# A change to a kernel

A Trainium2 kernel in raw Bass. Each change is traced through the code before it is run; then its result is given, and at the end why.

## The inputs

From the reference program:

~~~python
D_MODEL = 1024
BATCH = 1
SEQ = 128
DEPTH = 2
DEC_BATCH = 1
DEC_SEQ = 1024
PAST_LEN = 128
GRID_W = 64
N_EVEN = (DEPTH + 1) // 2
N_ODD = DEPTH // 2
EPS = 1e-6
NEG = -1e30
CONV_W = 4
D_RNN = D_MODEL // 2
RG_BLOCKS = 8
RG_BLOCK = D_RNN // RG_BLOCKS
RG_C = 8.0
N_HEADS = 8
N_KV = 2
HEAD_DIM = 64
Q_GROUP = N_HEADS // N_KV
WINDOW = 128
ATT_BLOCK = 128
ROPE_AXIS = HEAD_DIM // 2
ROPE_BASE = 10000.0
EVEN_SPLIT = [D_RNN, 2 * D_RNN, 2 * D_RNN + N_HEADS * HEAD_DIM, 2 * D_RNN + (N_HEADS + N_KV) * HEAD_DIM]
EVEN_IN = 2 * D_RNN + (N_HEADS + 2 * N_KV) * HEAD_DIM
EVEN_OUT = D_RNN + N_HEADS * HEAD_DIM
DN_HEADS = 8
DN_DK = 128
DN_DV = 128
DN_CHUNK = 64
DN_HK = DN_HEADS * DN_DK
DN_HV = DN_HEADS * DN_DV
DN_QKV = 2 * DN_HK + DN_HV
ODD_IN = DN_QKV + DN_HV + 4 * DN_HEADS
D_FF = -(-8 * D_MODEL // (3 * 256)) * 256
kernel_name = "hybrid_flow_prefix_rglru_swa_gdn_step"
~~~

The reference program's inputs, by name, type and shape:

~~~text
x_prompt: float32 [1, 128, 1024]
x_sample: float32 [1, 1024, 1024]
c: float32 [1, 1024]
cache_attn_k: float32 [1, 1, 128, 2, 64]
cache_attn_v: float32 [1, 1, 128, 2, 64]
state_rglru: float32 [1, 1, 2, 512]
state_delta: float32 [1, 1, 2, 8, 128, 128]
c_ctx: float32 [1024]
w_mod: float32 [2, 1024, 6144]
b_mod: float32 [2, 6144]
g_mix: float32 [2, 1024]
g_ffn: float32 [2, 1024]
g_final: float32 [1024]
w_in_even: float32 [1, 1024, 1792]
conv_rg: float32 [1, 4, 512]
conv_rg_b: float32 [1, 512]
rg_wa: float32 [1, 2, 8, 64, 64]
rg_ba: float32 [1, 2, 512]
rg_wx: float32 [1, 2, 8, 64, 64]
rg_bx: float32 [1, 2, 512]
rg_lam: float32 [1, 2, 512]
attn_sink: float32 [1, 8]
w_out_even: float32 [1, 1024, 1024]
w_in_odd: float32 [1, 1024, 4128]
conv_dn: float32 [1, 4, 3072]
dn_a_log: float32 [1, 2, 8]
dn_dt_bias: float32 [1, 2, 8]
dn_o_norm: float32 [1, 128]
w_out_odd: float32 [1, 1024, 1024]
w_gu: float32 [2, 1024, 5632]
w_down: float32 [2, 2816, 1024]
~~~

## The kernel

This version passes the check below. Parts that the changes do not touch are left out, as marked.

~~~python
from contextlib import ExitStack
import numpy as np
import concourse.bass as bass
from concourse import mybir
F32 = mybir.dt.float32
F32R = mybir.dt.float32r
BF16 = mybir.dt.bfloat16
ACT = mybir.ActivationFunctionType
ALU = mybir.AluOpType
AX = mybir.AxisListType
ds = bass.ds
P = 128
D = 1024
KC = D // P
TP = 128
TL = 1024
T = TP + TL
NT = T // P
TW = 384
TT = T // TW
EPS = 1e-6
NEG = -1e30
RG_CH = 4
RG_C = 8.0
HD = 64
HEADS = 8
# ... lines 27 to 29 left out
FF_CH = 22
FF_G = FF_CH // 2
# ... lines 32 to 34 left out
FFN_PANELS = 6 * FF_G
# ... lines 36 to 42 left out
class Count:
    def __init__(self, nc, ctx, name):
        self.sem = ctx.enter_context(nc.semaphore(name))
        self.base = 0
    def wait(self, eng, n):
        eng.wait_ge(self.sem, n + self.base)
class Trunk:
    def __init__(self, nc, ctx, I, O):
        self.nc, self.I, self.O = nc, I, O
        self.top = (nc.sbuf_base + 31) // 32 * 32
        def sb(name, shape, dt=F32):
            t = self.at(name, shape, dt, self.top)
            self.top = (self.top + self.size(shape, dt) + 31) // 32 * 32
            return t
        self.psum = ctx.enter_context(nc.psum_tensor("psum", [P, 8, 512], F32))
        self.mod = sb("mod", [P, 96, 2])
        self.gain = sb("gain", [P, 5, KC])
        self.ones = sb("ones", [P, P])
# ... lines 61 to 66 stand in the diff
        self.wl = [sb(f"panel_low{i}", [P, 1024], F32R) for i in range(2)]
        self.h_at = self.top
        self.hh = sb("h_high", [P, KC, T], F32R)
        self.hl = sb("h_low", [P, KC, T], F32R)
        self.x_at = self.top
        self.x = sb("x", [P, KC, T])
        self.rest = self.top
        self.hi_chunk = self.h_at
        self.lo_chunk = self.h_at + 4 * KC * T
        def count(name):
            return Count(nc, ctx, name)
        self.raw_full = [count(f"raw_full{i}") for i in range(2)]
        self.split_high = count("split_high")
        self.split_low = count("split_low")
        self.panel_used = count("panel_used")
# ... lines 82 to 87 stand in the diff
        self.normed, self.normed_pool = count("normed"), count("normed_pool")
        self.high_ready = count("high_ready")
        self.low_ready = count("low_ready")
        self.low_pool = count("low_pool")
        self.shifted, self.high_pool = count("shifted"), count("high_pool")
        self.set_free = count("set_free")
        self.gate_ready = count("gate_ready")
# ... lines 95 to 97 left out
        self.added = count("added")
        self.down_full = count("down_full")
        self.mod_full = [count(f"mod_full{i}") for i in range(2)]
        self.mod_step = count("mod_step")
        self.rows_full, self.rows_ready = count("cond_rows_full"), count("cond_rows_ready")
    def at(self, name, shape, dt, offset):
        return self.nc.alloc_sbuf_tensor_at(name, shape, dt, offset=offset)
    @staticmethod
    def size(shape, dt=F32):
# ... lines 107 to 112 left out
        def sb(name, shape, dt=F32):
            t = self.at(f"{stage}_{name}", shape, dt, where[0])
            where[0] = (where[0] + self.size(shape, dt) + 31) // 32 * 32
            assert where[0] <= end, (stage, name, where[0] - end)
            return t
# ... lines 118 to 123 left out
        p0 = self.p0
# ... lines 125 to 129 left out
    def act_split(self, act, p, buf):
        act.wait_ge(self.raw_full[buf].sem, (p + (2 - buf)) * 8)
        if not (isinstance(p, int) and p < 2):
            act.wait_ge(self.panel_used.sem, p - 1)
        act.activation(self.wh[buf][:], self.raw[buf][:], ACT.Copy).then_inc(self.split_high.sem, 1)
# ... lines 135 to 139 left out
        p0, n = self.p0 + done, n - done
# ... lines 141 to 147 left out
FIRST_MOD = 8
MOD_LAYER = 24
class Mod:
    def __init__(self, s, name, offset, pairs=2):
        self.rows = s.at(f"{name}_cond_rows", [P, 2, D], F32, offset)
        self.panels = [s.at(f"{name}_mod_panels{i}", [P, 2, D], F32, offset + 8192 * (i + 1))
                       for i in range(pairs)]
def sp_mod(s, sp, m, g, par):
    if not (isinstance(g, int) and g < FIRST_MOD + 2):
        sp.wait_ge(s.mod_step.sem, 5 * g - 6)
    sp.dma_start(m.panels[par][:], s.I["wmod"][ds(2 * g, 2)].rearrange("a p n -> p a n")
                 ).then_inc(s.mod_full[par].sem, 16)
def dve_mod(s, dve, panels, rows, g):
    for a in range(2):
        for m in range(2):
            n = 2 * a + m
            if n or not isinstance(g, int) or g > 0:
                dve.wait_ge(s.mod_step.sem, 5 * g + n)
            s.nc.vector.tensor_tensor_reduce(
                out=s.psum[:, 6:8, :], in0=panels[:, a, :].rearrange("p (b w) -> p b w", b=2),
                in1=rows[:, m, :].rearrange("p (b w) -> p b w", b=2), scale=1.0, scalar=0.0,
                op0=ALU.mult, op1=ALU.add, accum_out=s.acc[:, a, m:m + 1]).then_inc(s.mod_step.sem, 1)
    dve.wait_ge(s.mod_step.sem, 5 * g + 4)
    to = s.mod[:, ds(2 * g, 2), :]
    dve.tensor_tensor(to, to, s.acc[:], ALU.add).then_inc(s.mod_step.sem, 1)
def dve_mod_ring(s, dve, m, g, par):
# ... lines 174 to 205 stand in the diff
        act.activation(std[0:n, :], s.psum[0:n, self.BANKS[0], 0:TW], ACT.Sqrt, bias=s.eps[0:n, 0:1]
                       ).then_inc(s.std_ready.sem, 1)
    def inverse(self, dve, std):
        s, n = self.s, self.ROWS * TT
        s.std_ready.wait(dve, 1)
        dve.reciprocal(std[0:n, :], std[0:n, :]).then_inc(s.rstd_ready.sem, 1)
    def spread(self, pe, std):
        s = self.s
        s.rstd_ready.wait(pe, 1)
        for t in range(TT):
            rows = slice(self.ROWS * t, self.ROWS * (t + 1))
            pe.matmul(s.psum[:, self.BANKS[t], 0:TW], s.ones[rows, :], std[rows, :], start=True, stop=True
                      ).then_inc(s.mean_ready.sem, 1)
    def scale_back(self, act, rstd, t):
        s = self.s
        s.mean_ready.wait(act, t + 2)
# ... lines 222 to 228 stand in the diff
        self.s, self.layer, self.which = s, layer, which
        shift, scale = (SH1, SC1) if which == 0 else (SH2, SC2)
        self.squares = squares
        self.sh = (layer * 6 + shift) * 8
        self.sc = (layer * 6 + scale) * 8
        sb = s.placer(f"norm{layer}{which}", s.rest, s.rest + 46080)
        self.std = [sb(f"std{i}", [P, TW]) for i in range(TT)]
        self.rstd = [sb(f"rstd{i}", [P, TW]) for i in range(TT)]
# ... lines 237 to 247 left out
    def act(self, act):
        s = self.s
        self.squares.root(act, self.std[0])
        for t in range(TT):
            self.squares.scale_back(act, self.rstd[t], t)
        mine, pools = self.dves(), len(self.POOL)
        def high(t, n):
            c = mine[n]
            s.normed.wait(act, t * len(mine) + n + 1)
            for o, w, i in segments(t):
                a = act.activation(s.hh[:, c, t * TW + o:t * TW + o + w], self.xn[:, c, o:o + w],
                                   ACT.Identity, bias=s.mod[:, self.sh + c, i:i + 1])
            a.then_inc(s.high_ready.sem, 1)
        def shift(t, n):
            c = self.POOL[n]
            s.normed_pool.wait(act, t * pools + n + 1)
            if t == n == 0:
                s.modvec_ready.wait(act, 1)
            for o, w, i in segments(t):
                xs = self.xn[:, c, o:o + w]
                a = act.activation(xs, xs, ACT.Identity, bias=s.mod[:, self.sh + c, i:i + 1],
                                   scale=s.onep[:, c, i:i + 1])
            a.then_inc(s.shifted.sem, 1)
        def high_pool(t, n):
            s.shifted.wait(act, t * pools + n + 1)
            act.activation(s.hh[:, self.POOL[n], t * TW:(t + 1) * TW], self.xn[:, self.POOL[n], :], ACT.Copy
                           ).then_inc(s.high_pool.sem, 1)
        for t in range(TT):
            for n in range(len(mine)):
                high(t, n)
# ... lines 278 to 284 stand in the diff
    def pool(self, pool):
        s, pools = self.s, len(self.POOL)
        for t in range(TT):
            cols = slice(t * TW, (t + 1) * TW)
            s.rstd_ready.wait(pool, t + 2)
            for i, c in enumerate(self.POOL):
# ... lines 291 to 298 left out
    def dve(self, dve):
        s, x = self.s, self.s.x
        self.squares.inverse(dve, self.std[0])
        for i in range(2):
            v = dve.scalar_tensor_tensor(s.onep[:, :, i], s.mod[:, self.sc:self.sc + KC, i], 1.0,
                                         s.gain[:, 2 * self.layer + self.which, :], ALU.add, ALU.mult)
        v.then_inc(s.modvec_ready.sem, 1)
        s.modvec_ready.wait(dve, 1)
        mine = self.dves()
        for t in range(TT):
            s.rstd_ready.wait(dve, t + 2)
            for n, c in enumerate(mine):
                if t >= 1:
                    s.low_ready.wait(dve, (t - 1) * len(mine) + n + 1)
                for o, w, i in segments(t):
                    v = dve.scalar_tensor_tensor(self.xn[:, c, o:o + w], x[:, c, t * TW + o:t * TW + o + w],
                                                 s.onep[:, c, i:i + 1], self.rstd[t][:, o:o + w],
                                                 ALU.mult, ALU.mult)
                v.then_inc(s.normed.sem, 1)
            for n, c in enumerate(mine):
                s.high_ready.wait(dve, t * len(mine) + n + 1)
                for o, w, i in segments(t):
                    cols = slice(t * TW + o, t * TW + o + w)
                    v = dve.scalar_tensor_tensor(s.hl[:, c, cols], self.xn[:, c, o:o + w],
                                                 s.mod[:, self.sh + c, i:i + 1],
                                                 s.hh[:, c, cols].bitcast(F32), ALU.add, ALU.subtract)
                v.then_inc(s.low_ready.sem, 1)
# ... lines 326 to 335 left out
class First:
# ... lines 337 to 343 left out
        sb = s.placer("first", s.rest, s.rest + 46080)
        self.sq = [sb(f"square{i}", [P, T]) for i in range(2)]
        self.sum = sb("square_sum", [P, T])
        self.std = sb("std", [P, TW])
        self.rstd = sb("rstd", [P, T])
        self.cond = sb("cond", [P, KC, 32])
        self.rows = sb("mod_rows", [P, self.COLS])
# ... lines 351 to 357 left out
        s, I = self.s, self.s.I
# ... lines 359 to 370 left out
    def act(self, act):
        s, x = self.s, self.s.x
        act.wait_ge(s.rows_full.sem, 16)
        act.activation(self.cond[:], self.cond[:], ACT.Silu).then_inc(s.rows_ready.sem, 1)
        for c in range(KC):
            act.wait_ge(self.x_full[c // 2], 32)
            if c >= 3:
                act.wait_ge(self.summed, c - 2)
            to = self.sum if c == 0 else self.sq[c % 2]
            act.activation(to[:], x[:, c, :], ACT.Square).then_inc(s.squared.sem, 1)
        n = 32 * TT
        act.wait_ge(self.consts, 16 * 3)
        s.mean_ready.wait(act, 1)
        act.activation(self.std[0:n, :], s.psum[0:n, 6, 0:TW], ACT.Sqrt, bias=s.eps[0:n, 0:1]
                       ).then_inc(s.std_ready.sem, 1)
        for t in range(TT):
            s.mean_ready.wait(act, t + 2)
            act.activation(self.rstd[:, t * TW:(t + 1) * TW], s.psum[:, Squares.BANKS[t], 0:TW], ACT.Copy,
                           scale=float(D // 32)).then_inc(s.rstd_ready.sem, 1)
        act.wait_ge(s.raw_full[0].sem, 16)
        act.activation(s.wh[0][:], s.raw[0][:], ACT.Copy).then_inc(s.split_high.sem, 1)
        act.wait_ge(self.mod_full, 1)
        act.activation(self.rows[:], s.psum[:, 3, :], ACT.Copy).then_inc(self.rows_copied, 1)
        s.act_split(act, 1, 1)
        for c in range(KC):
            s.normed.wait(act, KC + c + 1)
            act.activation(s.hh[:, c, :], x[:, c, :], ACT.Copy).then_inc(s.high_ready.sem, 1)
    def pe(self, pe):
        s, psum = self.s, self.s.psum
        def mods(k):
            if k % 2 == 0:
                pe.wait_ge(self.w_full[k // 2], 32)
            for i in range(self.TILES):
                mm = pe.matmul(psum[32 * i:32 * (i + 1), 3, :], self.cond[:, k, :],
                               self.w[k][:, i * self.COLS:(i + 1) * self.COLS], start=k == 0, stop=k == KC - 1)
            return mm
        pe.wait_ge(s.rows_ready.sem, 1)
        mods(0)
        mods(1)
        pe.wait_ge(self.consts, 16 * 3)
        pe.wait_ge(self.summed, KC - 1)
        for t in range(TT):
            mm = pe.matmul(psum[32 * t:32 * (t + 1), 6, 0:TW], s.ones[:, 0:32], self.sum[:, t * TW:(t + 1) * TW],
                           start=True, stop=True)
        mm.then_inc(s.mean_ready.sem, 1)
        mods(2)
        mods(3)
        s.rstd_ready.wait(pe, 1)
        for t in range(TT):
            rows = slice(32 * t, 32 * (t + 1))
            pe.matmul(psum[:, Squares.BANKS[t], 0:TW], s.ones[rows, :], self.std[rows, :], start=True, stop=True
                      ).then_inc(s.mean_ready.sem, 1)
        for k in range(4, KC):
            mm = mods(k)
        mm.then_inc(self.mod_full, 1)
        pe.wait_ge(self.rows_copied, 1)
        for b in range(4):
            mm = pe.transpose(psum[:, 4, b * P:(b + 1) * P], self.rows[:, b * P:(b + 1) * P], s.ident[:])
        mm.then_inc(self.rows_turned, 1)
# ... lines 430 to 435 left out
    def panels(self, pe):
        s = self.s
        for k in range(KC):
            self.wait_chunk(pe, k)
            for i in range(2):
# ... lines 441 to 443 left out
                for t in range(TT):
                    cols = slice(t * TW, (t + 1) * TW)
# ... lines 446 to 457 left out
    def dve(self, dve):
        s, x, psum = self.s, self.s.x, self.s.psum
        dve.sem_inc(s.set_free.sem, 2)
        dve.sem_inc(s.added.sem, 2)
        dve.sem_inc(s.mod_step.sem, 5 * FIRST_MOD)
        for c in range(1, KC):
            s.squared.wait(dve, c + 1)
            if c > 1:
                dve.wait_ge(self.summed, c - 1)
            dve.tensor_tensor(self.sum[:], self.sum[:], self.sq[c % 2][:], ALU.add).then_inc(self.summed, 1)
        n = 32 * TT
        s.std_ready.wait(dve, 1)
        dve.reciprocal(self.std[0:n, :], self.std[0:n, :]).then_inc(s.rstd_ready.sem, 1)
        s.rstd_ready.wait(dve, 4)
        for c in range(KC):
            dve.tensor_tensor(x[:, c, :], x[:, c, :], self.rstd[:], ALU.mult).then_inc(s.normed.sem, 1)
        dve.wait_ge(self.small, 16 * 2)
        dve.wait_ge(self.rows_turned, 1)
        for b in range(4):
            to = s.mod[:, b:16:4, :]
            turned = psum[:, 4, b * P:(b + 1) * P].rearrange("p (i z) -> p i z", z=32)[:, :, 0:2]
            v = dve.tensor_tensor(to, to, turned, ALU.add)
        v.then_inc(s.modvec_ready.sem, 1)
        s.modvec_ready.wait(dve, 1)
        for i in range(2):
            v = dve.scalar_tensor_tensor(s.onep[:, :, i], s.mod[:, KC:2 * KC, i], 1.0, s.gain[:, 0, :],
                                         ALU.add, ALU.mult)
        v.then_inc(s.modvec_ready.sem, 1)
        s.modvec_ready.wait(dve, 2)
        def low(c):
            s.high_ready.wait(dve, c + 1)
            dve.tensor_tensor(s.hl[:, c, :], x[:, c, :], s.hh[:, c, :].bitcast(F32), ALU.subtract
                              ).then_inc(s.low_ready.sem, 1)
        for c in range(KC):
            s.normed.wait(dve, c + 1)
            for i, (lo, hi) in enumerate(((0, TP), (TP, T))):
                v = dve.tensor_scalar(x[:, c, lo:hi], x[:, c, lo:hi], s.onep[:, c, i:i + 1], s.mod[:, c, i:i + 1],
                                      ALU.mult, ALU.add)
            v.then_inc(s.normed.sem, 1)
            if c and c - 1 not in self.POOL:
                low(c - 1)
        low(KC - 1)
# ... lines 500 to 509 left out
def pe_chunk(s, pe, buf, k):
    w = slice(k * P, (k + 1) * P)
    for t in range(TT):
        cols = slice(t * TW, (t + 1) * TW)
        mm = three_products(pe, s.psum[:, t, 0:TW], s.wh[buf][:, w], s.wl[buf][:, w], s.hh[:, k, cols],
                            s.hl[:, k, cols], k == 0, k == KC - 1)
# ... lines 516 to 526 left out
def pe_first_panels(s, pe, p, norm, groups=(0, 1)):
    for t in range(TT):
        cols = slice(t * TW, (t + 1) * TW)
# ... lines 530 to 556 left out
def in_proj_stage(s, even, norm):
    nc, psum, I, n = s.nc, s.psum, s.I, EVEN_PANELS
# ... lines 559 to 561 left out
    mult = [up(f"mult{d}", [P, T]) for d in range(2)]
# ... lines 563 to 572 left out
    last = end("last", [P, RG_CH, 2])
    with ExitStack() as ctx:
# ... lines 575 to 590 left out
        def _(sp):
            norm.sp(sp)
            s.rows_ready.wait(sp, 1)
            sp.dma_start(m.rows[:], I["cond"]).then_inc(s.rows_full.sem, 16)
# ... lines 595 to 611 left out
            for c, name in ((12, "k"), (13, "v")):
                freed(sp, PANEL_UNIT[c])
                sp.dma_start(s.O[name], even[:, c, 0:TP]).then_inc(stored, 16)
            sp.wait_ge(y_step, 2 * RG_CH)
            sp.dma_start(s.O["rg"], last[:]).then_inc(stored, 16)
# ... lines 617 to 652 left out
        def _(act):
            norm.act(act)
            act.wait_ge(s.rows_full.sem, 32)
            act.activation(m.rows[:], m.rows[:], ACT.Silu).then_inc(s.rows_ready.sem, 1)
# ... lines 657 to 659 left out
            act.activation(sp_[1][:], sp_[0][:], ACT.Exp, scale=-1.0).then_inc(sp_step, 1)
            act.wait_ge(sp_done, 1)
            act.activation(sp_[0][:], sp_[2][:], ACT.Ln).then_inc(sp_step, 1)
            def keep(p):
# ... lines 664 to 668 left out
                act.activation(tiled(even[:, p, :]), banks(s, PANEL_UNIT[p] % 2),
                               ACT.Gelu_apprx_tanh if 4 <= p < FIRST_Q else ACT.Copy).then_inc(s.set_free.sem, 1)
                if p + 2 <= n:
                    s.act_split(act, p + 2, p % 2)
            def front(c):
# ... lines 674 to 677 left out
                for j in range(4):
# ... lines 679 to 682 left out
                    act.activation(tiled(gate[j][:]), banks(s, (GATE_UNIT[c] + j) % 2), ACT.Sigmoid,
                                   bias=scalar(bias, c, j)).then_inc(s.set_free.sem, 1)
# ... lines 685 to 692 left out
                for d in range(2):
# ... lines 694 to 696 left out
                    act.activation(even[:, c, :], gate[2 * d][:], ACT.Square).then_inc(sq_ready, 1)
            def root(c):
                for d in range(2):
                    act.wait_ge(m_ready, 2 * c + (d + 1))
                    act.activation(mult[d][:], mult[d][:], ACT.Sqrt).then_inc(root_ready, 1)
# ... lines 702 to 709 left out
        def _(pool):
# ... lines 711 to 717 left out
            def weigh(c):
                for d in range(2):
                    b, x = gate[2 * d + 1], xc[c % 2]
                    freed(pool, GATE_UNIT[c] + 2 * d + 1)
                    for t in range(TT):
                        cols = slice(t * TW, (t + 1) * TW)
# ... lines 724 to 736 left out
        def _(dve):
            norm.dve(dve)
            def softplus():
                dve.wait_ge(sp_step, 2)
                dve.tensor_scalar(sp_[2][:], sp_[1][:], 1.0, None, ALU.add).then_inc(sp_done, 1)
# ... lines 742 to 756 left out
            def convolution(c, i):
# ... lines 758 to 763 left out
                for n, (tap, off) in enumerate(((0, -2), (1, -1), (3, 1))):
                    for m, (lo, hi) in enumerate(((0, TP), (TP, T))):
                        a, b = (lo - off, hi) if off < 0 else (lo, hi - off)
                        dve.wait_ge(conv_step, 7 * c + (2 * n + m + 1) if n else 7 * c + 1)
                        dve.scalar_tensor_tensor(xc[i][:, a:b], xr[:, a + off:b + off], scalar(conv, c, tap),
                                                 xc[i][:, a:b], ALU.mult, ALU.add).then_inc(conv_step, 1)
# ... lines 770 to 775 left out
            def scans(c):
                y = even[:, c, :]
                for d in range(2):
# ... lines 779 to 783 left out
                    for m, (lo, hi) in enumerate(((0, TP), (TP, T))):
                        cols = slice(lo, hi) if d == 0 else slice(hi - 1, lo - 1 if lo else None, -1)
# ... lines 786 to 789 left out
                for d in range(2):
                    at = TP - 1 if d == 0 else 0
                    dve.tensor_copy(scalar(last, c, d), mult[d][:, at:at + 1])
                dve.tensor_tensor(y, mult[0][:], mult[1][:], ALU.add).then_inc(y_step, 1)
# ... lines 794 to 796 left out
            def turn(c):
# ... lines 798 to 804 left out
                dve.tensor_tensor(x, x, turned, ALU.add).then_inc(turn_read, 1)
# ... lines 806 to 831 left out
def add_gated(s, dve, f, group, gate):
# ... lines 833 to 836 left out
    dve.scalar_tensor_tensor(xf[:, TP:TW], s.psum[:, b0, TP:TW], g[1], xf[:, TP:TW], ALU.mult, ALU.add)
    later = xf[:, TW:T].rearrange("p (t w) -> p t w", w=TW)
    return dve.scalar_tensor_tensor(later, s.psum[:, b0 + 1:b0 + 3, 0:TW], g[1], later, ALU.mult, ALU.add)
def out_proj_stage(s, layer, squares, y_last=None, back=None):
    p0, n = s.p0, OUT_PANELS
    reload = layer == 1
    has_mod = layer == 0
    MOD0 = FIRST_MOD + 4
    if has_mod:
        mods = Mod(s, "out", s.rest + 10 * 4 * T)
    with ExitStack() as ctx:
        x_in = ctx.enter_context(s.nc.semaphore(f"x_in{layer}"))
        block = ctx.enter_context(s.nc.Block())
        @block.sync
        def _(sp):
            sp.dma_start(s.x[:], s.x_dram if reload else s.I["x"]).then_inc(x_in, 16)
            if has_mod:
                sp.dma_start(mods.rows[:], s.I["cond"]).then_inc(s.rows_full.sem, 16)
# ... lines 855 to 864 left out
            s.pool_stream(pool, n)
        @block.scalar
        def _(act):
            if reload:
                act.activation(s.hh[:, KC - 1, :], y_last, ACT.Copy).then_inc(back.high, 1)
# ... lines 870 to 878 stand in the diff
                s.set_free.wait(pe, f + 1)
                if reload and f == 0:
                    pe.wait_ge(back.low, KC)
# ... lines 882 to 887 stand in the diff
                dve.wait_ge(back.high, KC)
                dve.tensor_tensor(s.hl[:, KC - 1, :], y_last, s.hh[:, KC - 1, :].bitcast(F32), ALU.subtract
                                  ).then_inc(back.low, 1)
            dve.wait_ge(x_in, 16)
            if has_mod:
                dve.wait_ge(s.rows_ready.sem, 3)
            for f in range(n):
                if has_mod:
# ... lines 896 to 903 stand in the diff
def ffn_stage(s, layer, norm, squares):
    p0 = s.p0
    gate_vec = (layer * 6 + GA2) * 8
    sb = s.placer(f"ffn{layer}", s.rest, s.rest + 74592)
    mid_h = [sb(f"mid_high{i}", [P, T], F32R) for i in range(4)]
# ... lines 909 to 911 left out
    added, used = s.added, s.panel_used
    has_mod = layer == 0
    if has_mod:
        mods = Mod(s, "ffn", s.rest + 10 * 4 * T)
    MOD0 = FIRST_MOD + 12
    with s.nc.Block() as block:
# ... lines 918 to 920 left out
        def _(sp):
            if has_mod:
                sp.dma_start(mods.rows[:], s.I["cond"]).then_inc(s.rows_full.sem, 16)
# ... lines 924 to 942 left out
        def _(act):
            s.act_split(act, p0 + 1, (p0 + 1) % 2)
            norm.act(act)
            if has_mod:
                act.wait_ge(s.rows_full.sem, 64)
                act.activation(mods.rows[:], mods.rows[:], ACT.Silu).then_inc(s.rows_ready.sem, 1)
            def hidden(c, slot, g_panel, buf):
# ... lines 950 to 957 left out
                act.activation(mid_h[slot][:], prod[:], ACT.Copy).then_inc(s.mid_high.sem, 1)
            def pair(j, q, par):
                buf = p0 % 2
                hidden(2 * j, 2 * par, q, buf)
                hidden(2 * j + 1, 2 * par + 1, q + 2, buf)
            pair(0, p0, 0)
            with act.Fori(0, (FF_G - 1) // 2) as g:
                for i in range(2):
                    q = 12 * g + (start(1) + 6 * i)
# ... lines 967 to 974 stand in the diff
            def gate_up(c, g_panel, adds=None):
                s.gate_ready.wait(pe, c)
                if adds is not None:
                    added.wait(pe, adds)
                pe_panel(s, pe, g_panel, p0 % 2, 0)
                s.prod_ready.wait(pe, c)
                if adds is not None:
                    added.wait(pe, adds + 1)
                pe_panel(s, pe, g_panel + 1, (p0 + 1) % 2, 1)
            def down(j, p, par, last=False):
                for f in range(KC):
# ... lines 986 to 992 left out
                    else:
                        added.wait(pe, 8 * j + (f + 1))
                    for t in range(TT):
                        for i in range(2):
                            w = slice((4 * i + f % 4) * P, (4 * i + f % 4 + 1) * P)
                            cols = slice(t * TW, (t + 1) * TW)
                            mm = three_products(pe, s.psum[:, 3 * (f % 2) + t, 0:TW], s.wh[buf][:, w],
                                                s.wl[buf][:, w], mid_h[2 * par + i][:, cols],
                                                mid_l[2 * par + i][:, cols], i == 0, i == 1)
                    if f % 4 == 3:
# ... lines 1003 to 1008 stand in the diff
                for i in range(2):
                    j, q = 2 * g + (1 + i), 12 * g + (start(1) + 6 * i)
                    for k in range(2):
                        gate_up(2 * j + k, q + 2 * k, 8 * j - 7 if k == 0 else None)
                    down(2 * g + i, q + 4, i)
            last = FF_G - 1
            down(last, p0 + FFN_PANELS - 2, last % 2, True)
        @block.vector
        def _(dve):
# ... lines 1018 to 1029 left out
            def add(j, f, d_used):
# ... lines 1031 to 1034 left out
                added.wait(dve, 8 * j + (f + 1))
                add_gated(s, dve, f, f % 2, gate_vec).then_inc(added.sem, 1)
# ... lines 1037 to 1047 left out
            with dve.Fori(0, (FF_G - 1) // 2) as g:
                for i in range(2):
                    j, q = 2 * g + (1 + i), 12 * g + (start(1) + 6 * i)
                    for k in range(2):
                        product(2 * j + k, q + (2 + 2 * k))
                        if k == 0:
                            low(2 * j, 2 * (1 - i))
                            if has_mod:
                                for k_ in range(2):
                                    dve_mod_ring(s, dve, mods, 4 * g + (MOD0 + 8 + 2 * i + k_), k_)
                    for f in range(KC):
                        add(2 * g + i, f, q + 5)
                        if f == 1:
                            low(2 * j + 1, 2 * (1 - i) + 1)
# ... lines 1062 to 1069 stand in the diff
    for c, n in ((s.gate_ready, FF_CH), (s.prod_ready, FF_CH), (s.mid_high, FF_CH), (s.mid_low, FF_CH),
# ... lines 1071 to 1077 stand in the diff
    with nc.semaphore("y_stored") as y_stored, nc.Block() as block:
        @block.scalar
        def _(act):
            squares.root(act, std)
            for t in range(TT):
# ... lines 1083 to 1107 stand in the diff
def even_buffer(s):
    return s.at("even", [P, EVEN_PANELS, T], F32, s.rest)
def attention_stage(s, even):
    nc, psum, I = s.nc, s.psum, s.I
    sb = s.placer("att", s.x_at, s.rest)
    ctx_k = sb("ctx_k", [P, P])
# ... lines 1114 to 1119 left out
    sb = s.placer("att_hi", s.rest + EVEN_PANELS * 4 * T, s.rest + 74592)
    o_sb = sb("o", [P, 512])
    sink, nsink = sb("sink", [P, HEADS]), sb("neg_sink", [P, HEADS])
    top, negm, rows, es, den, rden = (sb(n, [P, HEADS]) for n in ("top", "negm", "rows", "es", "den", "rden"))
    r_sb = sb("inverse_by_feature", [P, 512])
    scale = HD ** -0.5
    with ExitStack() as ctx:
# ... lines 1127 to 1137 left out
        BLOCKS = NT
        def wait(eng, semaphore, n):
            if not (isinstance(n, int) and n <= 0):
                eng.wait_ge(semaphore, n)
        def chunks_of(i):
            return 1 if i == 0 else 3 if i in (1, BLOCKS - 1) else 4
        def window_of(i):
            first = max(i - 1, 1)
            last = min(i + 1, BLOCKS - 1)
# ... lines 1147 to 1150 left out
        STEPS = 4 * BLOCKS + 5
# ... lines 1152 to 1158 left out
        def _(pe):
# ... lines 1160 to 1165 left out
            def scores(i, par, c, prompt):
# ... lines 1167 to 1177 left out
                first, own, masked = window_of(i)
# ... lines 1179 to 1213 left out
            def spread(i):
                pe.wait_ge(rden_ready, i + 1)
                wait(pe, o_ready, i)
                for c in range(4):
                    for h in range(2):
                        one = rden[:, 2 * c + h:2 * c + h + 1].to_broadcast([P, HD])
# ... lines 1220 to 1235 left out
        def _(pool):
            def load_q(i, par):
                wait(pool, s_full, 4 * i - 4)
                pool.tensor_copy(q_blk[par][:], even[:, 8:12, i * P:(i + 1) * P]).then_inc(q_ready, 1)
# ... lines 1240 to 1247 left out
        def _(act):
# ... lines 1249 to 1259 left out
            def copy_t(i, c):
# ... lines 1261 to 1263 left out
                act.activation(prob_t[c % 2][:, 0, 0:wide], psum[:, 4, 0:wide], ACT.Copy).then_inc(pt_act, 1)
            def copy_r(i):
                act.wait_ge(r_full, i + 1)
                wait(act, o_ready, i)
                act.activation(r_sb[:], psum[:, 7, :], ACT.Copy).then_inc(r_ready, 1)
            def high(i):
                act.wait_ge(o_ready, i + 1)
                act.activation(s.hh[:, 4:8, ds(i * P, P)], o_sb[:].rearrange("p (c w) -> p c w", w=P),
                               ACT.Copy).then_inc(y_high, 1)
            for c in range(RG_CH):
                act.activation(s.hh[:, c, :], even[:, c, :], ACT.Copy).then_inc(rg_high, 1)
# ... lines 1275 to 1288 left out
        def _(dve):
# ... lines 1290 to 1295 left out
            def largest(i, c, prev=None):
# ... lines 1297 to 1312 left out
                dve.tensor_tensor(es[:, two], negm[:, two], sink[:, two], ALU.add).then_inc(negm_ready, 1)
            def denominators(i):
                wait(dve, rden_ready, i)
                dve.tensor_tensor(den[:], rows[:], es[:], ALU.add).then_inc(den_ready, 1)
# ... lines 1317 to 1329 left out
            def low(i):
                cols = ds(i * P, P)
# ... lines 1332 to 1351 left out
BASE = 16
# ... lines 1353 to 1360 left out
        sb = s.placer("dn", s.x_at, s.rest + 75584)
# ... lines 1362 to 1379 left out
        self.rows = [self.qn, self.v_tok]
# ... lines 1381 to 1392 left out
        self.first = sb("first_of_rows", [P, P])
        self.low = sb("neg_masks", [P, 2, P], BF16)
        self.inv = [sb(f"inverse{d}", [P, NT, BASE]) for d in range(2)]
        self.part = [self.by_head[:, 2 * P:2 * P + NT * BASE].rearrange("p (n c) -> p n c", c=BASE),
                     sb("part1", [P, NT, BASE])[:]]
# ... lines 1398 to 1400 left out
def decay_stage(s, dn, norm):
    nc, psum, I, p0 = s.nc, s.psum, s.I, s.p0
    sb = s.placer("decay", s.rest, s.rest + 10 * 4 * T)
# ... lines 1404 to 1412 left out
    with ExitStack() as ctx:
# ... lines 1414 to 1440 left out
        def _(pe):
# ... lines 1442 to 1456 left out
            for i, q in enumerate((GC_, EG_)):
                for d in range(2):
                    at = (2 * i + d) * P
# ... lines 1460 to 1462 left out
        def _(act):
# ... lines 1464 to 1481 left out
            act.activation(gl[:], psum[:, 5, 0:2 * N].rearrange("p (d n) -> p d n", d=2), ACT.Copy,
                           scale=float(D)).then_inc(act_step, 1)
# ... lines 1484 to 1539 left out
def delta_stage(s, dn, back):
    nc, psum, I, p0 = s.nc, s.psum, s.I, s.p0
# ... lines 1542 to 1550 left out
    with ExitStack() as ctx:
# ... lines 1552 to 1571 left out
        fin_full, fin_ready, fin_stored, post_act, post_full, post_step, y_done, y_stored = (
# ... lines 1573 to 1593 left out
        def substitute(eng, d, h):
            step = 31 * h
            eng.wait_ge(rep_full[d], 16 * h + 16)
            rep, inv, part = dn.rep[d], dn.inv[d], dn.part[d]
            if d == 1:
                eng.tensor_tensor(inv[:], unit_of(), unit_of(), ALU.mult).then_inc(sub_step[d], 1)
            for i in range(BASE - 1):
                m = i if d == 0 else BASE - 1 - i
                cols = slice(m + 1, BASE) if d == 0 else slice(0, m)
# ... lines 1603 to 1616 left out
        PART = {"q": 0, "k": 1, "v": 2}
# ... lines 1618 to 1627 left out
        def _(sp):
# ... lines 1629 to 1631 left out
            def rows(h, q, to):
# ... lines 1633 to 1683 left out
        def _(pool):
# ... lines 1685 to 1714 left out
            def body(h, first, more):
# ... lines 1716 to 1721 left out
                def kd(d):
# ... lines 1723 to 1727 left out
                    to, k_tok, decay = by_block(dn.kd[d]), by_block(dn.k_tok), const(EK_, d)
# ... lines 1729 to 1732 left out
                def masked(d, c):
# ... lines 1734 to 1743 left out
                    cols = slice(g * TW, (g + 1) * TW)
# ... lines 1745 to 1751 left out
                for d in range(2):
                    pool.wait_ge(decay_act, 4 * h + (d + 1))
                    to, pt = by_block(dn.ub[d]), by_block(dn.pt[d])
# ... lines 1755 to 1789 left out
        def _(pe):
# ... lines 1791 to 1795 left out
            def spread(t):
                for i in range(TT):
                    rows = slice(32 * i, 32 * i + 32)
# ... lines 1799 to 2019 left out
        def _(act):
# ... lines 2021 to 2031 left out
            def square(n, t, sq, i):
# ... lines 2033 to 2185 left out
        def _(dve):
            tok = dn.tok[:].rearrange("p (v h) -> p v h", h=DN_H)
            TAPS = ((0, -2), (1, -1), (3, 1))
            def conv(name, out, i, h, m):
                part, x = PART[name], dn.raw[name]
                base = 7 * i - 7
# ... lines 2192 to 2242 left out
            def body(h, first, more):
# ... lines 2244 to 2261 left out
                for d in range(2):
                    for c in range(SLOTS):
                        n = 2 * SLOTS * h + (SLOTS * d + c)
                        g = c % 3
                        cols = slice(g * TW, (g + 1) * TW)
# ... lines 2267 to 2343 left out
def build(nc, I, O):
    with ExitStack() as ctx:
        s = Trunk(nc, ctx, I, O)
        even = even_buffer(s)
        squares = Squares(s)
# ... lines 2349 to 2453 left out
    I = {k[3:]: nc.dram_tensor(k, v.shape, mybir.dt.from_np(v.dtype), kind="ExternalInput").ap()
         for k, v in arrays.items()}
    O = {k: nc.dram_tensor(f"out_{k}", shape, F32, kind="ExternalOutput").ap() for k, shape in OUTS.items()}
# ... lines 2457 to 2459 left out
OUTS = {"y": (P, KC, T), "k": (P, TP), "v": (P, TP), "rg": (P, RG_CH, 2), "delta": (DN_H, 2, P, P)}
# ... lines 2461 to 2466 left out
~~~

## The check

Each version is built for the chip and then run in the instruction-level simulator with its race detector on. The run must end, and the outputs must be finite and agree with the reference within bounds. A version can fail by a data race, a semaphore race, a deadlock, NaN or inf, wrong values, a read of memory that it has not written, or a refusal by the build. The simulator fills memory that was never written with NaN and refuses most reads of bytes that still belong to an earlier tile.

## Change 1, to the kernel above

~~~diff
--- before.py
+++ after.py
@@ -61,6 +61,7 @@
         self.ident = sb("ident", [P, P])
         self.onep = sb("one_plus_scale", [P, KC, 2])
         self.eps = sb("eps", [P, 1])
+        self.one = sb("one_root", [P, 1])
         self.acc = sb("mod_sums", [P, 2, 2])
         self.raw = [sb(f"panel_raw{i}", [P, 1024]) for i in range(2)]
         self.wh = [sb(f"panel_high{i}", [P, 1024], F32R) for i in range(2)]
@@ -82,6 +83,8 @@
         self.p0 = 0
         self.modvec_ready = count("modvec_ready")
         self.squared = count("squared")
+        self.sums_taken = count("sums_taken")
+        self.gained = count("gained")
         self.mean_ready = count("mean_ready")
         self.std_ready = count("std_ready")
         self.rstd_ready = count("rstd_ready")
@@ -174,32 +177,35 @@
     dve.wait_ge(s.mod_full[par].sem, 8 * g - (48 + 8 * par))
     dve_mod(s, dve, m.panels[par], m.rows, g)
 class Squares:
-    STEPS = 2 * KC - 3
     BANKS = (6, 7, 5)
     ROWS = 32
+    FIRST = 3
     def __init__(self, s):
         self.s = s
-        self.acc, self.sq = (s.at(part, [P, T], F32, s.rest + (8 + i) * 4 * T)
-                             for i, part in enumerate(("square_sum", "square")))
-        self.late = [s.at(f"late_square{i}", [P, T], F32, s.rest + (2 + i) * 4 * T) for i in range(2)]
-    def dve(self, dve, f):
-        s, x = self.s, self.s.x[:, f, :]
-        if 2 <= f < KC - 2:
-            s.squared.wait(dve, 2 * f - 1)
-        to = self.acc if f == 0 else self.sq if f < KC - 2 else self.late[f - KC + 2]
-        dve.tensor_tensor(to[:], x, x, ALU.mult).then_inc(s.squared.sem, 1)
-        if 0 < f < KC - 2:
-            s.squared.wait(dve, 2 * f)
-            dve.tensor_tensor(self.acc[:], self.acc[:], self.sq[:], ALU.add).then_inc(s.squared.sem, 1)
-    def pe(self, pe):
-        s, parts = self.s, (self.acc, *self.late)
-        s.squared.wait(pe, 0)
-        for n, part in enumerate(parts):
+        self.ring = [s.at(f"square{i}", [P, T], F32, s.rest + at * 4 * T) for i, at in enumerate((2, 3, 6, 7, 8, 9))]
+        self.one = s.one
+    def ready(self, act):
+        act.activation(self.one[:], self.s.eps[:, 0:1], ACT.Sqrt)
+    def act(self, act, f):
+        s, to = self.s, self.ring[f % len(self.ring)]
+        if f >= len(self.ring):
+            s.sums_taken.wait(act, 1)
+        act.activation(to[:], s.x[:, f, :], ACT.Square).then_inc(s.squared.sem, 1)
+    def pe(self, pe, f):
+        s, first = self.s, self.FIRST
+        if f not in (first + 1, KC - 1):
+            return
+        last = f == KC - 1
+        for n in range(first, KC) if last else range(first):
+            s.squared.wait(pe, n + 1)
             for t in range(TT):
                 mm = pe.matmul(s.psum[self.ROWS * t:self.ROWS * (t + 1), self.BANKS[0], 0:TW],
-                               s.ones[:, 0:self.ROWS], part[:, t * TW:(t + 1) * TW],
-                               start=n == 0, stop=n == len(parts) - 1)
-        mm.then_inc(s.mean_ready.sem, 1)
+                               s.ones[:, 0:self.ROWS], self.ring[n % len(self.ring)][:, t * TW:(t + 1) * TW],
+                               start=n == 0, stop=n == KC - 1)
+        if last:
+            mm.then_inc(s.mean_ready.sem, 1)
+        else:
+            mm.then_inc(s.sums_taken.sem, 1)
     def root(self, act, std):
         s, n = self.s, self.ROWS * TT
         s.mean_ready.wait(act, 1)
@@ -222,7 +228,8 @@
         act.activation(rstd[:], s.psum[:, self.BANKS[t], 0:TW], ACT.Copy, scale=float(D // self.ROWS)
                        ).then_inc(s.rstd_ready.sem, 1)
     def done(self):
-        self.s.squared.base += self.STEPS
+        self.s.squared.base += KC
+        self.s.sums_taken.base += 1
 class Norm:
     POOL = (5, 6, 7)
     def __init__(self, s, ctx, layer, which, squares):
@@ -278,7 +285,6 @@
                 (shift, high_pool)[n % 2](t, n // 2)
             high_pool(t, len(self.POOL) - 1)
     def pe(self, pe):
-        self.squares.pe(pe)
         self.squares.spread(pe, self.std[0])
     def dves(self):
         return [c for c in range(KC) if c not in self.POOL]
@@ -870,9 +876,14 @@
             if has_mod:
                 act.wait_ge(s.rows_full.sem, 48)
                 act.activation(mods.rows[:], mods.rows[:], ACT.Silu).then_inc(s.rows_ready.sem, 1)
-            with act.Fori(0, n // 2) as g:
-                for i in range(2):
-                    s.act_split(act, 2 * g + (p0 + i + 1), (p0 + i + 1) % 2)
+            for f in range(n):
+                s.act_split(act, p0 + f + 1, (p0 + f + 1) % 2)
+                if f:
+                    s.set_free.wait(act, f + 2)
+                    squares.act(act, f - 1)
+            squares.ready(act)
+            s.set_free.wait(act, n + 2)
+            squares.act(act, n - 1)
         @block.tensor
         def _(pe):
             for f in range(n):
@@ -882,6 +893,7 @@
                     pe_chunk(s, pe, p0 % 2, KC - 1).then_inc(s.panel_used.sem, 1)
                 else:
                     pe_panel(s, pe, p0 + f, (p0 + f) % 2, f % 2)
+                squares.pe(pe, f)
         @block.vector
         def _(dve):
             if reload:
@@ -896,8 +908,6 @@
                     dve_mod_ring(s, dve, mods, MOD0 + f, f % 2)
                 dve.wait_ge(s.panel_used.sem, p0 + f + 1)
                 add_gated(s, dve, f, f % 2, (layer * 6 + GA1) * 8).then_inc(s.set_free.sem, 1)
-                s.set_free.wait(dve, f + 3)
-                squares.dve(dve, f)
     squares.done()
     s.p0 += n
     s.set_free.base += n
@@ -967,8 +977,20 @@
                     pair(2 * g + (1 + i), q, 1 - i)
                     s.act_split(act, q + 5, (p0 + 1) % 2)
                     s.act_split(act, q + 6, p0 % 2)
-            for p in range(p0 + FFN_PANELS - 1, p0 + FFN_PANELS + 1):
-                s.act_split(act, p, p % 2)
+            def weighted(f):
+                s.squared.wait(act, f + 1)
+                act.activation(s.x[:, f, :], s.x[:, f, :], ACT.Copy, scale=s.gain[:, 4, f:f + 1]
+                               ).then_inc(s.gained.sem, 1)
+            last = p0 + FFN_PANELS - 1
+            s.act_split(act, last, last % 2)
+            squares.ready(act)
+            for f in range(KC):
+                if f == 3:
+                    s.act_split(act, last + 1, (last + 1) % 2)
+                added.wait(act, 8 * (FF_G - 1) + f + 3)
+                squares.act(act, f)
+                if layer == 1 and 3 <= f < KC - 1:
+                    weighted(f - 3)
         @block.tensor
         def _(pe):
             norm.pe(pe)
@@ -1003,6 +1025,8 @@
                         mm.then_inc(used.sem, 1)
                     else:
                         mm.then_inc(s.down_full.sem, 1)
+                    if last:
+                        squares.pe(pe, f)
             pe_first_panels(s, pe, p0, norm)
             gate_up(1, p0 + 2)
             with pe.Fori(0, (FF_G - 1) // 2) as g:
@@ -1062,8 +1086,6 @@
             last = FF_G - 1
             for f in range(KC):
                 add(last, f, p0 + FFN_PANELS - 1)
-                added.wait(dve, 8 * last + f + 3)
-                squares.dve(dve, f)
     norm.done()
     squares.done()
     s.p0 += FFN_PANELS
@@ -1071,7 +1093,7 @@
                  (s.down_full, 6 * FF_G), (s.added, 8 * FF_G)):
         c.base += n
 def final_stage(s, squares):
-    nc, x, psum = s.nc, s.x, s.psum
+    nc, x = s.nc, s.x
     sb = s.placer("final", s.rest, s.rest + 64512)
     std = sb("std", [P, TW])
     rstd = [sb(f"rstd{i}", [P, TW]) for i in range(TT)]
@@ -1083,25 +1105,29 @@
                 squares.scale_back(act, rstd[t], t)
         @block.tensor
         def _(pe):
-            squares.pe(pe)
             squares.spread(pe, std)
         @block.vector
         def _(dve):
             squares.inverse(dve, std)
+            s.gained.wait(dve, KC // 2)
             for t in range(TT):
                 s.rstd_ready.wait(dve, t + 2)
-                for c in range(KC):
-                    xt = x[:, c, t * TW:(t + 1) * TW]
-                    v = dve.scalar_tensor_tensor(xt, xt, s.gain[:, 4, c:c + 1], rstd[t][:],
+                cols = slice(t * TW, (t + 1) * TW)
+                r = rstd[t][:].rearrange("p (o w) -> p o w", o=1).to_broadcast([P, KC // 2, TW])
+                part = x[:, 0:KC // 2, cols]
+                dve.tensor_tensor(part, part, r, ALU.mult).then_inc(s.normed.sem, 1)
+                for c in range(KC // 2, KC):
+                    v = dve.scalar_tensor_tensor(x[:, c, cols], x[:, c, cols], s.gain[:, 4, c:c + 1], rstd[t][:],
                                                  ALU.mult, ALU.mult)
                 v.then_inc(s.normed.sem, 1)
         @block.sync
         def _(sp):
             for t in range(TT):
-                s.normed.wait(sp, t + 1)
-                sp.dma_start(s.O["y"][:, :, t * TW:(t + 1) * TW], x[:, :, t * TW:(t + 1) * TW]
-                             ).then_inc(y_stored, 16)
-            sp.wait_ge(y_stored, 16 * TT)
+                for i in range(2):
+                    s.normed.wait(sp, 2 * t + i + 1)
+                    part = (slice(None), slice(i * KC // 2, (i + 1) * KC // 2), slice(t * TW, (t + 1) * TW))
+                    sp.dma_start(s.O["y"][part], x[part]).then_inc(y_stored, 16)
+            sp.wait_ge(y_stored, 32 * TT)
             for i in range(2):
                 n = (STREAM + PAD + 1 - i) // 2
                 sp.wait_ge(s.raw_full[i].sem, 16 * n)
~~~

### Trace

1. The diff, hunk by hunk.
   - Trunk: new `self.one` of [P,1], which takes 32 bytes; new counts `sums_taken` and `gained`.
   - `Squares`: `acc`, `sq` and `late` give way to a six-slot `ring` at `s.rest` slots 2, 3, 6, 7, 8, 9. Squaring moves from DVE to ACT. PE sums in two parts, after f=4 and f=7, into bank 6.
   - `done`: `squared.base` grows by 8, `sums_taken.base` by 1.
   - `Norm.pe` and the final stage lose `squares.pe`.
   - Out projection: the ACT `Fori` is unrolled with squares inside; PE calls `squares.pe(pe, f)` after each panel; the DVE squares are removed.
   - FFN: the ACT tail gains squares and `weighted`; PE calls `squares.pe` in the last `down`; the DVE squares are removed.
   - Final stage: half of `x` is multiplied in one broadcast `tensor_tensor`; y is stored in six DMAs.

2. Space, in bytes. 768+160+512+512+64+32+32+32 = 2112 for the small tiles, `one` included. Panels add 24576, giving 26688. `hh` and `hl` add 73728, giving 100416. `x` adds 36864, giving 137280 for `s.rest` above the base. The `dn` placer may run 75584 further, to 212864. The Trainium skill gives about 208 KiB usable, 212992. That leaves 128 bytes if the base is zero within that range. The value of `nc.sbuf_base` is not printed, so only a growth of 32 bytes is certain.

3. `ready` reads `s.eps[:, 0:1]`, which `First.act` already uses as a bias, and writes `self.one`, which nobody reads. Both calls are on ACT, in different blocks. This is harmless.

4. Out projection, ACT splits. The old loop gave p = p0+1 to p0+8; the new one gives `p0 + f + 1` for f=0..7, the same set and the same buffers. Closed.

5. Out projection, ACT squares. `set_free` starts at base+2, and add f raises it to f+3. At f=1 ACT waits `f + 2` = 3, which is add 0, then squares x chunk 0 into slot 2. At f=4 it waits 6, add 3. The last wait is n+2 = 10, add 7. Each square therefore follows its add. In layer 1, does slot 2 overlap `y_last`? ACT's own read of it raises `back.high`, for which DVE waits ahead of add 0, and DVE's read precedes add 0. Closed.

6. Deadlock in this stage? PE after panel 4 waits `squared` 1 to 3, which need adds 0 to 2 and the splits through p0+4; all precede panel 4's own needs. ACT square 6 waits `sums_taken` 1, which PE raises after panel 4. The split before it, p0+8, needs `panel_used` p0+7, reached after panel 6. The last PE part waits `squared` 8, which needs add 7, which needs `panel_used` p0+8, raised by panel 7 itself. No cycle.

7. Who else uses bank 6 in this block? `squares.pe` writes `s.psum[self.ROWS * t:self.ROWS * (t + 1), self.BANKS[0], 0:TW]` with `BANKS = (6, 7, 5)`: partitions 0 to 95 of bank 6, columns 0 to 383. In layer 0 `has_mod` is true, and DVE runs `dve_mod_ring(s, dve, mods, MOD0 + f, f % 2)` for every f. That calls `dve_mod`, whose four reduces have `out=s.psum[:, 6:8, :]`: all of banks 6 and 7. Before the change PE touched bank 6 only in the next block's `norm.pe`, after this block's modulation steps. Now PE writes there at f=4, inside the block.

8. Is there an order between the two at f=4? PE's path: panel 4, then waits `squared` 1, 2, 3, then nine matmuls. Those waits imply adds 0 to 2 only; panel 4's own wait, `s.set_free.wait(pe, f + 1)` = 5, also implies add 2. DVE's modulation steps for f=3 and f=4 come after add 2 in DVE order, and nothing in PE's waits covers them. On the other side, DVE after add 4 goes to the modulation of f=5. Its waits are `mod_full` and `mod_step`. Its last wait on PE was `panel_used` ≥ p0+5, raised at the end of panel 4, before the square matmuls. The next, p0+6, comes only after the four reduces of f=5. So those reduces and the nine matmuls write the same bytes of bank 6 with no semaphore between them.

9. Could `mod_step` order them indirectly? DVE raises it, and SP waits for it to refill `m.panels`; PE has no wait on it in the printed helper or in this block's printed diff part. SP's DMA completion does not depend on PE's square sums. The suspicion stands: an unordered TensorE write and VectorE write on one bank and quadrant. The Trainium skill names this a collision which the hardware does not arbitrate.

10. A second consequence in the same place. Even if timing separates them, the partial sums of chunks 0 to 2 stay in bank 6 until f=7, where n=3 to 7 accumulate with `start=False`. The reduces of f=5, 6 and 7 write their products over the partial sums. The skill states that VectorE writes leave the written-bits alone, so the second part adds onto those products. The mean square would be wrong on every schedule that reaches it.

11. Does the FFN repeat this? Its modulation steps sit in the DVE loop before `add(2 * g + i, ...)`, so the last printed ones precede the adds of pair 9. PE's first part in the last `down` waits `squared` 3, behind adds 0 to 2 of pair 10. These are ordered, and no printed modulation step follows. In slots, `last % 2` = 0 means the last `down` reads `mid_h[0]`, `mid_h[1]` and the matching lows. Slots 2 and 3 are `mid_h[2]` and `mid_h[3]`; the definitions for slots 6 to 9 are left out.

12. FFN tail waits: split `last + 1` at f=3 needs `panel_used` = last, raised by PE at f=3 with no wait on later squares. PE at f=7 signals `down_full` or `used` before `squares.pe`, so add 7 can proceed. No cycle.

13. Final stage: `weighted` runs at f=3 to 6 for chunks 0 to 3, after `squared` f+1. DVE waits `gained` 4 before touching them. `normed` gets two increments per t, and SP waits 1 to 6; six DMAs of 16 give 96 = `32 * TT`. Closed.

14. Ranking. Steps 8 and 10 have one cause, in the layer-0 out projection. The missing order in step 8 holds on every schedule and is met when PE or DVE reaches bank 6, before the spoilt sum of step 10 reaches an output. With the race detector on, the forecast is a data race on PSUM bank 6 between PE's early square sums and DVE's modulation reduces; wrong values would follow otherwise. The tight space of step 2 is a lesser risk.

Verdict before the run: it fails with a data race (chance of passing: 4 in 100).

### Result

The version failed with a data race.

~~~text
PsumBankConflict: PSUM bank conflict (core 0): PE WRITE(psum) and the earlier DVE WRITE(psum) both use PSUM bank 6, partitions 0-31, and nothing orders them: the earlier instruction is DVE instruction #412 and engine PE is only synchronized with DVE instructions through #393.
Prior Instruction I-4784 : DVE TENSOR_TENSOR_REDUCE wait:S[mod_step]>=83 out=[dt.float32@psum_set+3072:[[4096, 128], [1, 1024]], dt.float32@mod_sums_56_set+3:[[4, 128], [1, 1]]] in=[dt.float32@out_mod_panels0_3981_set+1024:[[2048, 128], [1, 1024]], dt.float32@out_cond_rows_3980_set+1024:[[2048, 128], [1, 1024]], 0, 1] isa_opcode=174 verify=True op_name=TENSOR_TENSOR_REDUCE rd1_en=True subdim=0 shape=CustomDveShape.TTSS imm2=0.0 row=1 perf_max=0 stateful=False 
Current Instruction I-4459 :  PE Matmult wait:S[squared]>=9 out=[dt.float32@psum_set+3072:[[4096, 32], [1, 384]]] in=[dt.float32@square0_67_set:[[1152, 128], [1, 384]], dt.float32@ones_51_set:[[128, 128], [1, 32]]] start_tensor_calc=True stop_tensor_calc=False tile_size=(128, 32) tile_position=(0, 0) 
~~~

## Trying a fix

Steps 7, 8 and 10 found it: `mod_step` 83 is panel 4's fourth reduce (#412), `squared` 9 the first early sum, and PE is synchronized only through #393. Ordering alone would leave step 10's overwrite; with modulation, both parts must follow add 7, in this stage alone.

~~~diff
--- before.py
+++ after.py
@@ -894,5 +894,10 @@
                 else:
                     pe_panel(s, pe, p0 + f, (p0 + f) % 2, f % 2)
-                squares.pe(pe, f)
+                if not has_mod:
+                    squares.pe(pe, f)
+            if has_mod:
+                s.set_free.wait(pe, n + 2)
+                for f in (squares.FIRST + 1, KC - 1):
+                    squares.pe(pe, f)
         @block.vector
         def _(dve):
~~~

`set_free` n + 2 comes from add 7, behind every modulation reduce of the block, so nothing overwrites the sums. ACT square 6 then waits for the late `sums_taken`, but its split p0 + 8 and all adds precede that wait without it, so no cycle arises. Counts and space stay. The main risk is a second fault behind this one: left-out users of bank 6 or the ring slots in the FFN and decay stages, or the tight space. Chance of passing: 77 in 100.

The patched version passed the check.

The pass confirms that waiting for add 7 clears the conflict and closes no cycle; the patched version was not run on a chip. It cures both the missing order and the overwrite, but gives up the early first part in the layer-0 out projection. "both parts must follow add 7" is too strong: the first part needs only the f=7 reduces before it. "all adds precede that wait" is false: add 7 need not, though it does not depend on it.

## Why change 1 failed

The deciding rule is in the PSUM page of the Trainium skill: two engines that access one bank and quadrant at the same time collide, and the chip does not arbitrate. Before the change, `self.squares.pe(pe)` stood in `Norm.pe`, in the next block, after all these reduces. On a chip the writes could collide if they met in time, and the sum would be spoilt in any case, since the reduces of f=6 and f=7 always land between the first part and the end of the second.

The trace in hindsight. The forecast was right, by the right cause. Steps 7 and 8 decided it.

Step 10 is false in one part: "The reduces of f=5, 6 and 7 write their products over the partial sums". Those of f=5 are unordered and may come first; f=6 and f=7 are certain, because add 5 waits for `panel_used` p0+6. Nor does the whole second part have to follow those reduces: the matmuls of n=3 to 5 need no add later than add 5, so only n=6 and n=7 are sure to follow the reduces of f=6, and only n=7 those of f=7. Its conclusion stands. In the patched version both parts follow every reduce of the block, so this second fault is gone too.

The result settles step 2's doubt: the build placed the 32 added bytes. Step 11 agrees with the patched version, whose FFN reduces still write `s.psum[:, 6:8, :]` and pass. Steps 11 and 12 rested partly on left-out lines.

To carry over. When PSUM accumulation is moved earlier into a loop, list every access that another engine makes to those banks in that loop, reads and throwaway outputs of fused reduces included, and check both the ordering at each matmul of the sum and what is written between its parts.
